# A change to a kernel

A Trainium2 kernel in raw Bass. Each change is traced through the code before it is run; then its result is given, and at the end why.

## The inputs

From the reference program:

~~~python
D_MODEL = 1024
BATCH = 1
SEQ = 512
DEPTH = 2
HEAD_DIM_ATTN = 64
N_HEADS_SB = 8
N_HEADS_DIL = 8
WIDTH_SB = N_HEADS_SB * HEAD_DIM_ATTN
WIDTH_DIL = N_HEADS_DIL * HEAD_DIM_ATTN
ATTN_WIDTH = WIDTH_SB + WIDTH_DIL
DIL_CONFIGS = ((128, 1), (512, 4), (2048, 16))
Q_BLOCK = 128
NUM_BUCKETS = 32
MAX_DISTANCE = 2048
N_HEADS_MLSTM = 8
HEAD_DIM_MLSTM = D_MODEL // N_HEADS_MLSTM
MLSTM_WIDTH = N_HEADS_MLSTM * HEAD_DIM_MLSTM
MLSTM_CHUNK = 128
CONV_WIDTH = 4
FORGET_BIAS_LO = 3.0
FORGET_BIAS_HI = 6.0
D_FF = 2816
N_EVEN = (DEPTH + 1) // 2
N_ODD = DEPTH // 2
EPS = 1e-6
RMS_EPS = 1e-6
LN_EPS = 1e-5
MIX_WIDTH = D_MODEL
POOL_WIDTH = MIX_WIDTH // 2
POOL_WINDOWS = (2, 4, 8, 16)
POOL_GROUPS = len(POOL_WINDOWS)
POOL_GROUP_DIM = POOL_WIDTH // POOL_GROUPS
SSM_WIDTH = MIX_WIDTH - POOL_WIDTH
SSM_GROUP_DIM = 16
SSM_GROUPS = SSM_WIDTH // SSM_GROUP_DIM
SSM_STATE = 64
DT_MIN = 0.001
DT_MAX = 0.1
CONV_CHANNELS = D_MODEL
CONV_KERNEL = 31
N_EVEN_2 = (DEPTH + 1) // 2
def setup_inputs(seed=0):
    out = dict(first_inputs(seed))
    for name, value in second_inputs(seed + 1).items():
        if name != "x":
            out[name + "_2"] = value
    return out
def setup_inputs(seed=0):
    import zlib
    import numpy as np
    out = dict(_drawn_inputs(seed))
    spreads = {}
    factors = {'mlstm_head_g': 21.919,
     'even_norm_2': 3.741,
     'pool_scale_2': 7.115,
     'ssm_log_dt_2': 41.688,
     'ssm_a_re_2': 64.0,
     'ssm_a_im_2': 37.752,
     'ssm_b_re_2': 55.376,
     'ssm_b_im_2': 50.432,
     'ssm_c_re_2': 54.648,
     'ssm_c_im_2': 51.72,
     'odd_norm_2': 4.361,
     'conv_b_2': 22.722,
     'conv_ln_g_2': 18.569,
     'conv_ln_b_2': 51.012}
    for name, (base, spread) in spreads.items():
        noise = np.random.default_rng([zlib.crc32(name.encode()), seed]).standard_normal(out[name].shape)
        drawn = base * np.exp(spread * noise) if base else spread * noise
        out[name] = jnp.asarray(drawn.astype(out[name].dtype))
    for name, factor in factors.items():
        out[name] = (out[name] * factor).astype(out[name].dtype)
    return out
~~~

## The kernel

This version passes the check below. Parts that the changes do not touch are left out, as marked.

~~~python
from contextlib import ExitStack
import numpy as np
import concourse.bass as bass
from concourse import mybir
F32 = mybir.dt.float32
F32R = mybir.dt.float32r
ALU = mybir.AluOpType
ACT = mybir.ActivationFunctionType
AX = mybir.AxisListType
P = 128
T = 512
D = 1024
KD = D // P
FF = 2816
KF = FF // P
# ... lines 16 to 20 left out
EPS_RMS = 1e-6
EPS_LN = 1e-5
CONV_K = 31
PAD = CONV_K - 1
# ... lines 25 to 33 left out
for _name, _kinds in (("ffn0", "f"), ("attn", "a"), ("ffn1", "f"), ("ffn2", "f"), ("mlstm", "m"),
                      ("ffn3", "f"), ("even", "e"), ("odd", "o")):
# ... lines 36 to 42 left out
BLK, TILE = {}, {}
_b = _t = 0
for _name, _n in SECTIONS:
    BLK[_name], TILE[_name] = _b, _t
    _b += _n
    _t += KD if _name.endswith(("dn", "glu")) else _n
NBLK = dict(SECTIONS)
BLOCKS = _b
SPLIT = {}
_c = 0
for _name, _n in (("ffn0", 8), ("attn", 8), ("ffn1", 8), ("ffn2", 8), ("mlstm", 8), ("ffn3", 8), ("even", 8),
# ... lines 54 to 61 stand in the diff
_c = 0
for _name, _n in (("norm_g", 96), ("even_norm", 8), ("odd_norm", 8), ("final_norm", 8), ("pool_scale", 4),
                  ("ssm_d", 4), ("conv_b", 8), ("ln_g", 8), ("ln_b", 8), ("head_g", 8), ("conv_w", 31 * 8),
                  ("mconv_w", 4 * 16), ("log_dt", 16), ("a_re", 16), ("a_im", 16), ("b_i", 1), ("b_f", 1)):
    VEC[_name] = _c
    _c += _n
NVEC = _c
GCOL = {"ffn0.pre": 0, "ffn0.post": 8, "attn.pre": 16, "attn.post": 24, "ffn1.pre": 32, "ffn1.post": 40,
# ... lines 70 to 75 left out
    return bass.AP(tensor=scratch.tensor, offset=scratch.offset + P - 1,
                   ap=[[w - 1, P], [STRIP_W, HEADS], [1, T]])
def build(nc, x_in, weights, vecs, consts, rel_bias, buckets, w_gates, pool_w, bst, cst, scratch, out):
    ctx = ExitStack()
    with ctx:
        def sem(name):
            return ctx.enter_context(nc.semaphore(name))
        def chunks(ap, n=None):
            return ap.rearrange("p (a n) -> p a n", n=n or T)
        def at(buf, i):
            return buf[:, bass.ds(i, 1), :].rearrange("p a n -> p (a n)")
        base = (nc.sbuf_base + 31) // 32 * 32
        X, XH, XL, HF, MIX = 0, 4096, 8192, 12288, 16384
# ... lines 89 to 94 left out
        xh = chunks(place("xh", XH, 4096, F32R)[:, :])
        xl = chunks(place("xl", XL, 4096, F32R)[:, :])
        xs = place("xs", XH, 8192)
        xh_f = xh.bitcast(F32)
        sq = chunks(xs[:, 0:4096])
        hf_f = place("hf", HF, 4096)
        hf = chunks(hf_f[:, :])
        mix = place("mix", MIX, 24576)
        hh = chunks(place("hh", MIX, KF * T, F32R)[:, :])
        hl = chunks(place("hl", MIX + KF * T, KF * T, F32R)[:, :])
        raw = chunks(place("raw", RAW, RING * SLOT)[:, :], SLOT)
        wh = chunks(place("wh", WH, 2 * SLOT, F32R)[:, :], SLOT)
        wl = chunks(place("wl", WL, 2 * SLOT, F32R)[:, :], SLOT)
        wh_f, hh_f = wh.bitcast(F32), hh.bitcast(F32)
        rest = [REST]
        def sb(name, cols):
            rest[0] += cols
            return place(name, rest[0] - cols, cols)
        cst_sb = sb("consts", NCONST)
# ... lines 114 to 119 stand in the diff
        sg = hf[:, 0:2, :]
        ht = hf[:, 2:4, :]
        ident = cst_sb[:, C_ID:C_ID + P]
# ... lines 123 to 128 stand in the diff
        qkT = chunks(region(0, 16 * T))
        va = chunks(region(8192, 4 * T))
        vd = chunks(region(10240, 4 * T))
        strip = chunks(region(12288, HEADS * T))
        mqk = chunks(region(0, 16 * T))
        mv = region(8192, 4 * D).rearrange("p (a n) -> p a n", n=D)
        sigo = chunks(region(12288, KD * T))
# ... lines 136 to 139 left out
        gpad = region(0, KD * (T + PAD)).rearrange("p (a n) -> p a n", n=T + PAD)
        cc = chunks(region(4608, KD * T))
        zz = chunks(region(8704, KD * T))
        banks = ctx.enter_context(nc.psum_tensor("banks", [P, 8, T], F32))
        lin = [banks[:, i, :] for i in range(4)]
        ps_n = banks[:, 7, :]
        w_loaded = [sem(f"w_loaded{i}") for i in range(RING)]
        blocks_done = sem("blocks_done")
        tiles_freed = sem("tiles_freed")
        gate_act = sem("gate_act")
# ... lines 150 to 156 stand in the diff
        scaled = sem("scaled")
        x_ready = sem("x_ready")
        prep = sem("prep")
        prep_act = sem("prep_act")
        prep_pe = sem("prep_pe")
# ... lines 162 to 166 left out
        pool_turn = sem("pool_turn")
        tab = sem("tab")
        w_hi = sem("w_hi")
        w_split = sem("w_split")
        t_ready = sem("t_ready")
        hi_ready = sem("hi_ready")
        h_hi = sem("h_hi")
        h_lo = sem("h_lo")
# ... lines 175 to 244 left out
        o_sig = sem("o_sig")
# ... lines 246 to 255 left out
        s_v = sem("s_v")
        s_y = sem("s_y")
        s_ych = sem("s_ych")
        s_ym = sem("s_ym")
# ... lines 260 to 265 stand in the diff
            return vec[:, col:col + 1]
        def high_part(act, name, s, k=0):
            if isinstance(k, int) and BLK[name] + k + s + 2 >= BLOCKS:
                return
            act.wait_ge(w_loaded[(s + 2) % RING], 16 * (BLK[name] // RING + (s + 2) // RING + 1) + 4 * k)
            act.wait_ge(blocks_done, BLK[name] + s + 1 + k)
            act.activation(wh[:, s % 2, :], raw[:, (s + 2) % RING, :], ACT.Copy).then_inc(w_hi, 1)
        def low_part(pool, name, s, k=0):
            if isinstance(k, int) and BLK[name] + k + s + 2 >= BLOCKS:
                return
            pool.wait_ge(w_hi, BLK[name] + s + 3 + k)
            pool.tensor_tensor(wl[:, s % 2, :], raw[:, (s + 2) % RING, :], wh_f[:, s % 2, :],
                               ALU.subtract).then_inc(w_split, 1)
        def first_parts(eng, low):
            for s in range(2):
                if low:
                    eng.wait_ge(w_hi, s + 1)
                    eng.tensor_tensor(wl[:, s, :], raw[:, s, :], wh_f[:, s, :], ALU.subtract).then_inc(w_split, 1)
                else:
                    eng.wait_ge(w_loaded[s], 16)
                    eng.activation(wh[:, s, :], raw[:, s, :], ACT.Copy).then_inc(w_hi, 1)
        def low_parts(pool, name):
            with pool.Fori(0, NBLK[name] // 4) as i:
                for s in range(4):
                    low_part(pool, name, s, 4 * i)
# ... lines 291 to 297 stand in the diff
                c = order[j] if order else j
                pool.wait_ge(hi_ready, SPLIT[key] + j + 1)
                pool.tensor_tensor(xl[:, c, :], (hf if src is None else src)[:, c, :], xh_f[:, c, :],
                                   ALU.subtract).then_inc(xn_ready, 1)
        DT, XR, PHI, R_, EM, SER, MASK, E1, SI, S2, CO, NR, NI, KRE, KIM, DEN, TA, TB = range(0, 288, 16)
        NMX, LSUM, RL = 288, 296, 304
# ... lines 304 to 310 left out
        def prep_tensor(pe):
            pe.wait_ge(prep, 2)
            for hh in range(HEADS):
                if hh >= 2:
                    pe.wait_ge(prep_act, hh - 1)
# ... lines 316 to 319 left out
        def prep_scalar(act):
# ... lines 321 to 326 left out
            act.activation(std[:, 0:1], vec[:, 0:1], ACT.Copy).then_inc(a_w, 1)
            act.activation(std[:, 1:2], vec[:, 0:1], ACT.Copy).then_inc(a_oev, 1)
            act.activation(std[:, 2:3], vec[:, 0:1], ACT.Copy).then_inc(a_oev2, 1)
            act.activation(std[:, 3:4], vec[:, 0:1], ACT.Copy).then_inc(a_tc, 1)
            act.activation(std[:, 4:5], vec[:, 0:1], ACT.Copy).then_inc(m_ebc, 1)
            act.activation(std[:, 5:6], vec[:, 0:1], ACT.Copy).then_inc(m_sqr, 1)
            act.activation(std[:, 6:7], vec[:, 0:1], ACT.Copy).then_inc(s_buc, 1)
            for hh in range(HEADS):
                act.wait_ge(prep_pe, hh + 1)
                act.activation(lines[:, hh, :].rearrange("p (a n) -> p a n", a=2),
                               banks[:, 2 * (hh % 2):2 * (hh % 2) + 2, 0:320], ACT.Copy).then_inc(prep_act, 1)
            act.wait_ge(prep_act, HEADS)
            act.dma_start(scratch, region(0, HEADS * STRIP_W)).then_inc(strip_out, 16)
# ... lines 340 to 343 left out
            act.activation(col(SI), col(PHI), ACT.Sin, scale=TWO_PI).then_inc(prep_exp, 1)
            act.activation(col(S2), col(PHI), ACT.Sin, scale=TWO_PI / 2).then_inc(prep_exp, 1)
        def prep_vector(dve):
            chain = [0]
            def link(ins):
                chain[0] += 1
                ins.then_inc(prep, 1)
                dve.wait_ge(prep, chain[0])
# ... lines 352 to 357 stand in the diff
            dve.memset(rstd[:, 2:3], 0.0).then_inc(m_p, 1)
            dve.memset(rstd[:, 3:4], 0.0).then_inc(m_dn, 1)
            dve.memset(rstd[:, 4:5], 0.0).then_inc(m_hid, 2)
            dve.memset(rstd[:, 5:6], 0.0).then_inc(s_rot, 2)
            dve.memset(rstd[:, 7:8], 0.0).then_inc(a_t, 2)
            dve.memset(rstd[:, 8:9], 0.0).then_inc(conv_act, 2)
            dve.memset(rstd[:, 11:12], 0.0).then_inc(h_lo, 2)
            dve.memset(rstd[:, 9:10], 0.0).then_inc(s_pr, 1)
            dve.memset(rstd[:, 10:11], 0.0).then_inc(s_ym, 1)
            dve.memset(rstd[:, 6:7], 0.0).then_inc(s_ych, 1)
# ... lines 368 to 379 left out
            tt(col(PHI), col(TA), col(TB), ALU.subtract).then_inc(prep_x, 1)
# ... lines 381 to 431 left out
        def attention_in_scalar(act):
            for c in range(16):
                high_part(act, "attn.qk", c % 4, c - c % 4)
                act.activation(qkT[:, c, :], lin[c % 4], ACT.Copy,
                               scale=0.125 if c // 4 % 2 == 0 else 1.0).then_inc(tiles_freed, 1)
# ... lines 437 to 465 left out
        def attention_tensor(pe):
            with pe.Fori(0, 4) as i:
                for e in range(2):
# ... lines 469 to 491 left out
                    for kb in range(4):
                        dst = zcols(kb)
# ... lines 494 to 524 left out
        def attention_scalar(act):
            with act.Fori(0, 4) as i:
                for e in range(2):
                    u = 2 * i + e
                    def exps(qb):
                        act.wait_ge(a_mx, 4 * u + qb + 1)
                        n = P * (qb + 1)
                        act.activation(ssb[qb % 2][:, 0:n], ssb[qb % 2][:, 0:n], ACT.Exp,
                                       bias=small[:, NMX + qb:NMX + qb + 1],
# ... lines 534 to 822 left out
        def tables_scalar(act, n):
            act.wait_ge(tab, n + 1)
            act.activation(at(sinT, n), at(sinT, n), ACT.Sin, scale=TWO_PI)
            act.activation(at(cosT, n), at(cosT, n), ACT.Sin, scale=TWO_PI).then_inc(tab_act, 1)
# ... lines 827 to 844 left out
        def even_tensor(pe):
# ... lines 846 to 875 left out
            pe.wait_ge(xn_ready, SPLIT["glu"] + 4)
            pe.wait_ge(tiles_freed, FREE0 + TILE["even.glu"])
            for b in range(4):
                pe.wait_ge(w_split, BLK["even.glu"] + b + 1)
                if b >= 2:
                    pe.wait_ge(tiles_freed, FREE0 + TILE["even.glu"] + 2 * b - 2)
                for vg in range(2):
                    for k in range(4):
                        last = product3(pe, lin[2 * (b % 2) + vg], b % 2, 4 * vg + k, xh[:, k, :], xl[:, k, :],
                                        k == 0, k == 3)
                last.then_inc(blocks_done, 1)
# ... lines 887 to 893 stand in the diff
            pe.wait_ge(tiles_freed, FREE0 + TILE["even.out"])
        def even_scalar(act):
            for lo, dst, func in ((0, uin, ACT.Copy), (8, zin, ACT.Silu)):
                with act.Fori(0, 2) as i:
                    for m in range(4):
                        high_part(act, "even.in", m, 4 * i + lo)
                        act.activation(at(dst, 4 * i + m), lin[m], func).then_inc(tiles_freed, 1)
                        tables_scalar(act, 4 * i + (lo + m))
            act.wait_ge(e_t, 1)
            for q in range(2):
                act.activation(bt[q], banks[:, 4 + q, :], ACT.Copy).then_inc(e_btc, 1)
            def take(c, j):
# ... lines 906 to 909 left out
                act.activation(bi[j % 2], banks[:, 5, :], ACT.Copy).then_inc(s_buc, 1)
# ... lines 911 to 916 left out
            for b in range(4):
                high_part(act, "even.glu", b)
                if b >= 2:
                    act.wait_ge(tiles_freed, FREE0 + TILE["even.glu"] + 2 * b - 2)
                act.activation(sig_e[b % 2], lin[2 * (b % 2) + 1], ACT.Sigmoid).then_inc(e_sig, 1)
# ... lines 922 to 925 left out
        def residual(dve, name):
            with dve.Fori(0, 2) as i:
                for m in range(4):
                    dve.wait_ge(blocks_done, BLK[name] + 4 * i + m + 1)
                    dve.tensor_tensor(at(x, 4 * i + m), at(x, 4 * i + m), lin[m], ALU.add).then_inc(tiles_freed, 1)
        def even_vector(dve):
# ... lines 932 to 942 left out
            tt(bb[0], bb[0], bb_t[0], ALU.subtract).then_inc(e_bb, 1)
            tt(bb[1], bb[1], bb_t[1], ALU.add).then_inc(e_bb, 1)
# ... lines 945 to 948 left out
            with dve.Fori(0, 4) as c:
                for j in range(4):
# ... lines 951 to 964 left out
                    tt(r3, r3, r2, ALU.subtract).then_inc(s_v, 1)
                    dve.wait_ge(s_v, 3 * n + 3)
                    dve.tensor_tensor_scan(yi, decay, r3, 0.0, ALU.mult, ALU.add).then_inc(s_y, 1)
                    dve.wait_ge(s_y, n + 1)
                dve.wait_ge(s_ym, 4 * c + 5)
                stt(at(uin, c), at(uin, c), vec[:, bass.ds(c + VEC["ssm_d"], 1)], banks[:, 6, :],
                    ALU.mult, ALU.add).then_inc(s_ych, 1)
            dve.wait_ge(s_ych, 5)
            dve.memset(small[:, 0:1], 0.0).then_inc(t_ready, 4)
            dve.wait_ge(s_ych, 5)
            steps = 0
            for g, w in enumerate((2, 4, 8, 16)):
                u_g = uin[:, 4 + g, :]
                src, k = u_g, 1
                while k < w:
                    dst = win[:, steps % 2, :]
                    dve.tensor_copy(dst[:, 0:k], src[:, 0:k])
                    tt(dst[:, k:T], src[:, k:T], src[:, 0:T - k], ALU.add).then_inc(e_win, 1)
# ... lines 983 to 989 left out
                tt(r_pool[g][:, 0:16], r_pool[g][:, 0:16], u_g[:, 0:16], ALU.subtract).then_inc(e_pool, 1)
            for b in range(4):
                dve.wait_ge(e_sig, b + 1)
                tt(hf[:, 4 + b, :], lin[2 * (b % 2)], sig_e[b % 2], ALU.mult).then_inc(tiles_freed, 2)
                dve.wait_ge(tiles_freed, FREE0 + TILE["even.glu"] + 2 * b + 2)
                tt(hf[:, 4 + b, :], hf[:, 4 + b, :], zin[:, 4 + b, :], ALU.mult).then_inc(t_ready, 1)
            for g in range(4):
                dve.wait_ge(e_pm, g + 1)
                c0 = VEC["pool_scale"] + g
                stt(hf[:, g, :], banks[:, 4 + g % 2, :], vec[:, c0:c0 + 1], zin[:, g, :],
                    ALU.mult, ALU.mult).then_inc(t_ready, 1)
            residual(dve, "even.out")
        def even_pool(pool):
            pool.wait_ge(xn_ready, SPLIT["even"] + 8)
            for dst, src in ((b_raw[0], bst[0]), (b_raw[1], bst[1]), (c_raw[0], cst[0]), (c_raw[1], cst[1])):
                pool.dma_start(dst, src).then_inc(e_loaded, 16)
# ... lines 1006 to 1021 left out
                    tt(pr[1], si, yi, ALU.mult)
                    tt(pr[2], si, yr, ALU.mult)
                    tt(pr[3], co, yi, ALU.mult).then_inc(s_pr, 1)
                pool.wait_ge(s_ym, 4 * c + 5)
            split_low(pool, "glu", 4, uin)
# ... lines 1027 to 1034 stand in the diff
                last = pe.matmul(banks[:, 6, :], ones, cc[:, c, :], start=(c == 0), stop=(c == KD - 1))
            last.then_inc(o_sum, 1)
            sumsq_of(pe, squares, 64)
            pe.wait_ge(xn_ready, SPLIT["odd.y"] + 8)
            pe.wait_ge(tiles_freed, FREE0 + TILE["odd.out"])
        def odd_scalar(act):
            with act.Fori(0, 4) as i:
# ... lines 1042 to 1049 stand in the diff
                    act.activation(at(zz, 4 * i + m), lin[m], ACT.Silu).then_inc(tiles_freed, 1)
            act.wait_ge(sumsq_ready, norm_no["odd.ln"])
# ... lines 1052 to 1060 stand in the diff
                act.activation(cc[:, c, :], cc[:, c, :], ACT.Silu, bias=vec[:, b:b + 1]).then_inc(o_s, 1)
            split_high(act, "odd.y")
            for s in range(NBLK["odd.out"]):
                high_part(act, "odd.out", s % 4, s - s % 4)
        def odd_vector(dve):
            ts, tt, stt = dve.tensor_scalar, dve.tensor_tensor, dve.scalar_tensor_tensor
            dve.memset(gpad[:, :, 0:PAD], 0.0).then_inc(o_v, 1)
            dve.wait_ge(o_v, 1)
# ... lines 1069 to 1079 stand in the diff
                       ALU.add).then_inc(o_v, 1)
                    for tap in range(1, CONV_K):
                        dve.wait_ge(o_v, (CONV_K - 1) * (2 * i + s) + tap + 1)
                        last = stt(c, g[:, tap:tap + T], w(tap), c, ALU.mult, ALU.add)
                        last.then_inc(o_v if tap < CONV_K - 1 else o_conv, 1)
            dve.wait_ge(o_sum, 1)
            ts(mean, banks[:, 6, :], 1.0 / D, None, ALU.mult).then_inc(o_cen, 1)
# ... lines 1087 to 1093 stand in the diff
            for c in range(KD):
# ... lines 1095 to 1107 stand in the diff
                last = pe.matmul(ps_n, ones, buf[:, c, :], start=(c == 0), stop=(c == KD - 1))
            last.then_inc(sumsq_ready, 1)
        def product3(pe, dst, q, t, in_hi, in_lo, first, last):
            cols = slice(t * P, (t + 1) * P)
            pe.matmul(dst, wh[:, q, cols], in_hi, start=first, stop=False)
            pe.matmul(dst, wl[:, q, cols], in_hi, start=False, stop=False)
            return pe.matmul(dst, wh[:, q, cols], in_lo, start=False, stop=last)
        def block_mm(pe, dst, q, hi, lo, n=KD, k0=0, total=KD):
            for k in range(n):
                last = product3(pe, dst, q, k, hi[:, k0 + k, :], lo[:, k0 + k, :], k0 + k == 0,
                                k0 + k == total - 1)
            last.then_inc(blocks_done, 1)
        block = ctx.enter_context(nc.Block())
        @block.sync
        def _(sp):
            for dst, src in ((cst_sb[:, :], consts), (vec[:, :], vecs), (x, x_in)):
                sp.dma_start(dst, src).then_inc(in_loaded, 16)
            def load(i, s):
                sp.dma_start(raw[:, s, :], weights[bass.ds(4 * i + s, 1)].rearrange("b p n -> (b p) n")
                             ).then_inc(w_loaded[s], 16)
            for s in range(RING):
                load(0, s)
            with sp.Fori(1, BLOCKS // RING) as i:
# ... lines 1131 to 1143 stand in the diff
                    for s in range(4):
                        pe.wait_ge(w_split, BLK[name] + s + 1 + 4 * i)
                        pe.wait_ge(tiles_freed, FREE0 + TILE[name] + 4 * i + s - 3)
                        block_mm(pe, lin[s], s % 2, xh, xl)
            def token_major(name):
                for half in range(2):
                    pe.wait_ge(tiles_freed, FREE0 + TILE[name] + 4 * half)
                    for b in range(4):
                        pe.wait_ge(w_split, BLK[name] + 4 * half + b + 1)
                        for kk in range(2):
                            k = 2 * b + kk
                            cols = slice(kk * T, (kk + 1) * T)
                            for t in range(4):
                                tok = slice(t * P, (t + 1) * P)
                                pe.matmul(lin[t], xh[:, k, tok], wh[:, b % 2, cols], start=(k == 0), stop=False)
                                pe.matmul(lin[t], xh[:, k, tok], wl[:, b % 2, cols], start=False, stop=False)
                                last = pe.matmul(lin[t], xl[:, k, tok], wh[:, b % 2, cols], start=False,
# ... lines 1161 to 1170 stand in the diff
                            pe.wait_ge(tiles_freed, FREE0 + TILE[gu] + 4 * i + s - 2)
                        block_mm(pe, lin[s], s % 2, xh, xl)
                pe.wait_ge(tiles_freed, FREE0 + TILE[dn_])
                pe.wait_ge(h_lo, 2 + KF * (idx + 1))
                with pe.Fori(0, 2) as i:
                    for m in range(4):
                        pe.wait_ge(tiles_freed, FREE0 + TILE[dn_] + 4 * i + m - 3)
                        k0 = 0
                        for j, n in enumerate(DN):
# ... lines 1180 to 1191 stand in the diff
            token_major("attn.v")
# ... lines 1193 to 1204 stand in the diff
            linear("mlstm.qk")
            token_major("mlstm.v")
            pe.wait_ge(tiles_freed, FREE0 + TILE["mlstm.o"])
# ... lines 1208 to 1236 stand in the diff
                    elif u <= 6:
# ... lines 1238 to 1339 stand in the diff
            pre("odd.pre")
            odd_vector(dve)
# ... lines 1342 to 1353 stand in the diff
                        low_part(pool, gu, 2 * s, 4 * i)
                        low_part(pool, gu, 2 * s + 1, 4 * i)
                        pool.wait_ge(h_hi, KF * idx + 2 * i + s + 1)
                        pool.sem_inc(pool_turn, 1)
# ... lines 1358 to 1382 stand in the diff
            low_parts(pool, "odd.in")
            split_low(pool, "odd.y")
            for s in range(NBLK["odd.out"]):
                low_part(pool, "odd.out", s % 4, s - s % 4)
# ... lines 1387 to 1407 left out
def kernel(**inputs):
# ... lines 1409 to 1418 left out
    def ffn(layer, j):
        w8.append(pairs(blocks(a["ffn_w_gate"][layer, j]), blocks(a["ffn_w_up"][layer, j])))
        down = np.zeros((KD, P, len(DN) * SLOT), np.float32)
        down[:, :, 0:FF] = blocks(a["ffn_w_down"][layer, j])
        w8.append(down.reshape(KD, P, len(DN), SLOT).transpose(0, 2, 1, 3).reshape(-1, P, SLOT))
# ... lines 1424 to 1492 left out
~~~

## The check

Each version is built for the chip and then run in the instruction-level simulator with its race detector on. The run must end, and the outputs must be finite and agree with the reference within bounds. A version can fail by a data race, a semaphore race, a deadlock, NaN or inf, wrong values, a read of memory that it has not written, or a refusal by the build. The simulator fills memory that was never written with NaN and refuses most reads of bytes that still belong to an earlier tile. The race detector takes semaphore waits and drains, with what follows from them, as order. Queue order serves between TensorE's matmuls and transposes, except in the row-tile case below; on another engine it does not order a compute instruction's write after an earlier compute instruction's read, whatever the distance. It also counts as data races, when nothing orders them, two engines on one PSUM bank and 32-partition quadrant, reads included; two matmuls from different row tiles of one tiling mode into one bank and quadrant; and two Pool instructions in which different Q7 cores both read or both write the same 16 partitions, the cores being counted from each operand's start partition. A wait on an engine's compute instruction covers its earlier compute instructions. Most reads of SBUF or PSUM bytes last written under another tensor's name are refused, padding included.

## Change 1, to the kernel above

~~~diff
--- before.py
+++ after.py
@@ -54,8 +54,15 @@
                   ("glu", 4), ("even.y", 8), ("odd", 8), ("odd.y", 8), ("final", 8)):
     SPLIT[_name] = _c
     _c += _n
+TNO = {}
+_c = 0
+for _name, _n in SPLIT.items():
+    TNO[_name] = _c
+    _c += 0 if _name.startswith("ffn") else 4 if _name == "glu" else 8
 NORMS = ["ffn0.pre", "ffn0.post", "attn.pre", "attn.post", "ffn1.pre", "ffn1.post", "ffn2.pre", "ffn2.post",
          "mlstm.pre", "mlstm.post", "ffn3.pre", "ffn3.post", "even.pre", "odd.pre", "odd.ln", "final"]
+ACC = {n: i for i, n in enumerate(n for n in NORMS if n != "odd.ln")}
+ACC_STEPS = KD + 1
 PRE = [n for n in NORMS if not n.endswith(("post", "ln"))]
 UPD = ["ffn0", "attn", "ffn1", "ffn2", "mlstm", "ffn3", "even", "odd"]
 VEC = {}
@@ -114,6 +121,7 @@
         vec = sb("vecs", (NVEC + 7) // 8 * 8)[:, 0:NVEC]
         rstd = sb("rstd", T)
         std = sb("std", T)
+        acc = sb("acc", T)
         small = sb("small", 320)
         wg = sb("wg", KD * 2 * HEADS)
         pw = sb("pw", T)
@@ -123,6 +131,7 @@
         negtri = cst_sb[:, C_TRI:C_TRI + P]
         ones = cst_sb[:, C_ONE:C_ONE + P]
         negones = sb("negones", P)
+        eps = sb("eps", 8)
         def region(start, n):
             return mix[:, start:start + n]
         mix_sq = chunks(region(0, KD * T))
@@ -150,7 +159,11 @@
         in_loaded = sem("in_loaded")
         squares = sem("squares")
         sumsq_ready = sem("sumsq_ready")
-        var_ready = sem("var_ready")
+        acc_ready = sem("acc_ready")
+        branch_sq = sem("branch_sq")
+        gate_scaled = sem("gate_scaled")
+        up_scaled = sem("up_scaled")
+        g_mul = sem("g_mul")
         std_ready = sem("std_ready")
         rstd_ready = sem("rstd_ready")
         xn_ready = sem("xn_ready")
@@ -260,6 +273,7 @@
         tab_v = sem("tab_v")
         norm_no = {n: i for i, n in enumerate(NORMS)}
         pre_no = {n: i for i, n in enumerate(PRE)}
+        POSTS = ["ffn0", "attn", "ffn1", "ffn2", "mlstm", "ffn3"]
         FREE0 = 4
         def g_of(name, c):
             col = GCOL[name] + c
@@ -291,7 +305,7 @@
         def split_high(act, key, n=KD, src=None, order=None):
             for j in range(n):
                 c = order[j] if order else j
-                act.wait_ge(t_ready, SPLIT[key] + j + 1)
+                act.wait_ge(t_ready, TNO[key] + j + 1)
                 act.activation(xh[:, c, :], (hf if src is None else src)[:, c, :], ACT.Copy).then_inc(hi_ready, 1)
         def split_low(pool, key, n=KD, src=None, order=None):
             for j in range(n):
@@ -352,6 +366,8 @@
             link(dve.memset(rb[NB_BUCKETS:LB, :], 1.0))
             dve.wait_ge(strip_line, 64)
             link(dve.tensor_copy(rb8[0:LB, :, :], rb[0:LB, :].unsqueeze(2).to_broadcast([LB, HEADS, P])))
+            dve.memset(eps[:, 0:1], EPS_RMS)
+            dve.memset(eps[:, 1:2], EPS_LN)
             dve.memset(negones[:, :], -1.0).then_inc(tiles_freed, FREE0)
             dve.memset(rstd[:, 0:1], 0.0).then_inc(a_sadd, 2)
             dve.memset(rstd[:, 1:2], 0.0).then_inc(m_dm, 1)
@@ -887,7 +903,7 @@
             for g in range(4):
                 pe.wait_ge(e_pool, g + 1)
                 if g >= 2:
-                    pe.wait_ge(t_ready, SPLIT["even.y"] + 4 + g - 1)
+                    pe.wait_ge(t_ready, TNO["even.y"] + 4 + g - 1)
                 pe.matmul(banks[:, 4 + g % 2, :], pw[:, P * g:P * (g + 1)], r_pool[g], start=True,
                           stop=True).then_inc(e_pm, 1)
             pe.wait_ge(xn_ready, SPLIT["even.y"] + 8)
@@ -1027,8 +1043,8 @@
             low_parts(pool, "even.glu")
             split_low(pool, "even.y", order=Y_ORDER)
             low_parts(pool, "even.out")
-        sig_o = [region(12800 + T * s, T) for s in range(2)]
-        mean = region(13824, T)
+        sig_o = chunks(region(12800, KD * T))
+        mean = region(16896, T)
         def odd_tensor(pe):
             for c in range(KD):
                 pe.wait_ge(o_conv, c + 1)
@@ -1042,8 +1058,9 @@
                 for s in range(2):
                     high_part(act, "odd.in", 2 * s, 4 * i)
                     high_part(act, "odd.in", 2 * s + 1, 4 * i)
-                    act.wait_ge(tiles_freed, FREE0 + TILE["odd.in"] + 4 * i + 2 * s - 2)
-                    act.activation(sig_o[s], lin[2 * s + 1], ACT.Sigmoid).then_inc(o_sig, 1)
+                    g = gpad[:, bass.ds(2 * i + s, 1), PAD:PAD + T].rearrange("p a n -> p (a n)")
+                    act.activation(g, lin[2 * s], ACT.Copy)
+                    act.activation(at(sig_o, 2 * i + s), lin[2 * s + 1], ACT.Sigmoid).then_inc(tiles_freed, 2)
             with act.Fori(0, 2) as i:
                 for m in range(4):
                     high_part(act, "odd.in", m, 4 * i + 16)
@@ -1052,9 +1069,7 @@
             for c in range(KD):
                 act.wait_ge(o_cen, c + 2)
                 act.activation(sq[:, c, :], cc[:, c, :], ACT.Square).then_inc(squares, 1)
-            n = norm_no["odd.ln"]
-            act.wait_ge(var_ready, n + 1)
-            act.activation(std[:, :], std[:, :], ACT.Sqrt).then_inc(std_ready, 1)
+            take_std(act, "odd.ln")
             for c in range(KD):
                 act.wait_ge(o_n, c + 1)
                 b = VEC["ln_b"] + c
@@ -1069,11 +1084,11 @@
             cw = VEC["conv_w"]
             with dve.Fori(0, 4) as i:
                 for s in range(2):
-                    dve.wait_ge(o_sig, 2 * i + s + 1)
+                    dve.wait_ge(tiles_freed, FREE0 + TILE["odd.in"] + 4 * i + 2 * s + 2)
                     g = gpad[:, bass.ds(2 * i + s, 1), :].rearrange("p a n -> p (a n)")
                     c = at(cc, 2 * i + s)
-                    tt(g[:, PAD:PAD + T], lin[2 * s], sig_o[s], ALU.mult).then_inc(tiles_freed, 2)
-                    dve.wait_ge(tiles_freed, FREE0 + TILE["odd.in"] + 4 * i + 2 * s + 2)
+                    tt(g[:, PAD:PAD + T], g[:, PAD:PAD + T], at(sig_o, 2 * i + s), ALU.mult).then_inc(g_mul, 1)
+                    dve.wait_ge(g_mul, 2 * i + s + 1)
                     def w(tap):
                         return vec[:, bass.ds(2 * CONV_K * i + (cw + CONV_K * s + tap), 1)]
                     ts(c, g[:, 0:T], w(0), vec[:, bass.ds(2 * i + (VEC["conv_b"] + s), 1)], ALU.mult,
@@ -1087,7 +1102,7 @@
             dve.wait_ge(o_cen, 1)
             for c in range(KD):
                 tt(cc[:, c, :], cc[:, c, :], mean, ALU.subtract).then_inc(o_cen, 1)
-            norm_stats(dve, "odd.ln", eps=EPS_LN)
+            norm_stats(dve, "odd.ln")
             for c in range(KD):
                 b = VEC["ln_g"] + c
                 stt(cc[:, c, :], cc[:, c, :], vec[:, b:b + 1], rstd[:, :], ALU.mult, ALU.mult).then_inc(o_n, 1)
@@ -1095,13 +1110,27 @@
                 dve.wait_ge(o_s, c + 1)
                 tt(hf[:, c, :], cc[:, c, :], zz[:, c, :], ALU.mult).then_inc(t_ready, 1)
             residual(dve, "odd.out")
-        def norm_stats(dve, name, scale=1.0 / D, eps=EPS_RMS):
+        def take_std(act, name):
             n = norm_no[name]
-            dve.wait_ge(sumsq_ready, n + 1)
-            dve.tensor_scalar(std[:, :], ps_n, scale, eps, ALU.mult, ALU.add).then_inc(var_ready, 1)
+            which = 1 if name == "odd.ln" else 0
+            act.wait_ge(sumsq_ready, n + 1)
+            act.activation(std[:, :], ps_n, ACT.Sqrt, bias=eps[:, which:which + 1],
+                           scale=1.0 / D).then_inc(std_ready, 1)
+        def norm_stats(dve, name):
+            n = norm_no[name]
             dve.wait_ge(std_ready, n + 1)
             dve.reciprocal(rstd[:, :], std[:, :]).then_inc(rstd_ready, 1)
             dve.wait_ge(rstd_ready, n + 1)
+        def acc_start(dve, name):
+            dve.memset(acc[:, :], 0.0).then_inc(acc_ready, 1)
+        def acc_add(dve, name, chunk, k):
+            dve.wait_ge(acc_ready, ACC_STEPS * ACC[name] + 1 + k)
+            dve.tensor_tensor(acc[:, :], acc[:, :], chunk, ALU.add).then_inc(acc_ready, 1)
+        def sum_acc(pe, name):
+            pe.wait_ge(acc_ready, ACC_STEPS * (ACC[name] + 1))
+            if norm_no[name] > 0:
+                pe.wait_ge(std_ready, norm_no[name])
+            pe.matmul(ps_n, ones, acc[:, :], start=True, stop=True).then_inc(sumsq_ready, 1)
         def sumsq_of(pe, signal, base, buf=sq):
             for c in range(KD):
                 pe.wait_ge(signal, base + c + 1)
@@ -1131,13 +1160,11 @@
                 for s in range(RING):
                     sp.wait_ge(w_split, 4 * i + s - 3)
                     load(i, s)
-            sp.wait_ge(t_ready, SPLIT["final"] + 8)
+            sp.wait_ge(t_ready, TNO["final"] + 8)
             sp.dma_start(out, hf).then_inc(out_done, 16)
             sp.wait_ge(out_done, 16)
         @block.tensor
         def _(pe):
-            def sumsq(name, signal, base, buf=sq):
-                sumsq_of(pe, signal, base, buf)
             def linear(name, lo=0, hi=None):
                 hi = NBLK[name] if hi is None else hi
                 with pe.Fori(lo // 4, hi // 4) as i:
@@ -1161,10 +1188,21 @@
                                                  stop=(k == 7))
                         last.then_inc(blocks_done, 1)
             def ffn(name, idx):
-                pe.wait_ge(xn_ready, SPLIT[name] + 8)
                 gu, dn_ = name + ".gu", name + ".dn"
                 pe.wait_ge(tiles_freed, FREE0 + TILE[gu])
-                with pe.Fori(0, KF // 2) as i:
+                pe.wait_ge(w_split, BLK[gu] + 2)
+                for k in range(KD):
+                    pe.wait_ge(xn_ready, SPLIT[name] + k + 1)
+                    for s in range(2):
+                        last = product3(pe, lin[s], s, k, xh[:, k, :], xl[:, k, :], k == 0, k == KD - 1)
+                        if k == KD - 1:
+                            last.then_inc(blocks_done, 1)
+                for s in (2, 3):
+                    pe.wait_ge(w_split, BLK[gu] + s + 1)
+                    block_mm(pe, lin[s], s % 2, xh, xl)
+                    if s == 2:
+                        sum_acc(pe, name + ".pre")
+                with pe.Fori(1, KF // 2) as i:
                     for s in range(4):
                         pe.wait_ge(w_split, BLK[gu] + s + 1 + 4 * i)
                         if s % 2 == 0:
@@ -1180,12 +1218,11 @@
                             pe.wait_ge(w_split, BLK[dn_] + 3 * m + j + 1 + 12 * i)
                             block_mm(pe, lin[m], (3 * m + j) % 2, hh, hl, n=n, k0=k0, total=KF)
                             k0 += n
-                sumsq(name + ".post", tiles_freed, FREE0 + TILE[dn_])
+                sum_acc(pe, name + ".post")
             pe.wait_ge(in_loaded, 48)
             prep_tensor(pe)
-            sumsq("ffn0.pre", squares, 0)
             ffn("ffn0", 0)
-            sumsq("attn.pre", squares, 8)
+            sum_acc(pe, "attn.pre")
             pe.wait_ge(xn_ready, SPLIT["attn"] + 8)
             pe.wait_ge(tiles_freed, FREE0 + TILE["attn.qk"])
             linear("attn.qk")
@@ -1193,12 +1230,10 @@
             attention_tensor(pe)
             pe.wait_ge(tiles_freed, FREE0 + TILE["attn.out"])
             linear("attn.out")
-            sumsq("attn.post", tiles_freed, FREE0 + TILE["attn.out"], mix_sq)
-            sumsq("ffn1.pre", squares, 16)
+            sum_acc(pe, "attn.post")
             ffn("ffn1", 1)
-            sumsq("ffn2.pre", squares, 24)
             ffn("ffn2", 2)
-            sumsq("mlstm.pre", squares, 32)
+            sum_acc(pe, "mlstm.pre")
             pe.wait_ge(xn_ready, SPLIT["mlstm"] + 8)
             pe.wait_ge(tiles_freed, FREE0 + TILE["mlstm.qk"])
             gates_tensor(pe)
@@ -1208,29 +1243,24 @@
             linear("mlstm.o")
             mlstm_tensor(pe)
             linear("mlstm.out")
-            sumsq("mlstm.post", tiles_freed, FREE0 + TILE["mlstm.out"], mix_sq)
-            sumsq("ffn3.pre", squares, 40)
+            sum_acc(pe, "mlstm.post")
             ffn("ffn3", 3)
-            sumsq("even.pre", squares, 48)
+            sum_acc(pe, "even.pre")
             pe.wait_ge(xn_ready, SPLIT["even"] + 8)
             pe.wait_ge(tiles_freed, FREE0 + TILE["even.in"])
             linear("even.in")
             even_tensor(pe)
             linear("even.out")
-            sumsq("odd.pre", squares, 56, hf)
+            sum_acc(pe, "odd.pre")
             pe.wait_ge(xn_ready, SPLIT["odd"] + 8)
             pe.wait_ge(tiles_freed, FREE0 + TILE["odd.in"])
-            linear("odd.in", 0, 16)
-            pe.wait_ge(tiles_freed, FREE0 + TILE["odd.in"] + 16)
-            linear("odd.in", 16, 24)
+            linear("odd.in")
             odd_tensor(pe)
             linear("odd.out")
-            sumsq("final", squares, 72, hf)
+            sum_acc(pe, "final")
         @block.scalar
         def _(act):
-            def square_x(u):
-                if u > 0:
-                    act.wait_ge(sumsq_ready, norm_no[PRE[u]])
+            def square_x(u, ffn_name=None):
                 for c in range(KD):
                     if u == 0:
                         act.wait_ge(in_loaded, 48)
@@ -1238,102 +1268,130 @@
                         act.wait_ge(x_ready, 8 * (u - 1) + c + 1)
                     else:
                         act.wait_ge(tiles_freed, FREE0 + TILE[("even.out", "odd.out")[u - 7]] + c + 1)
-                    act.activation((sq if u <= 6 else hf)[:, c, :], x[:, c, :], ACT.Square).then_inc(squares, 1)
-            def take_std(name):
-                n = norm_no[name]
-                act.wait_ge(var_ready, n + 1)
-                act.activation(std[:, :], std[:, :], ACT.Sqrt).then_inc(std_ready, 1)
+                    if ffn_name:
+                        act.activation(xh[:, c, :], x[:, c, :], ACT.Copy,
+                                       scale=g_of(ffn_name + ".pre", c)).then_inc(hi_ready, 1)
+                    act.activation(hf[:, c, :], x[:, c, :], ACT.Square).then_inc(squares, 1)
             def branch_out(name):
-                n = norm_no[name.split(".")[0] + ".post"]
-                act.wait_ge(sumsq_ready, n)
                 per = NBLK[name] // KD
                 dst = sq if per > 1 else mix_sq
                 with act.Fori(0, 2) as i:
                     for m in range(4):
                         for j in range(per):
                             high_part(act, name, per * m + j, 4 * per * i)
-                        act.activation(at(hf, 4 * i + m), lin[m], ACT.Copy)
-                        act.activation(at(dst, 4 * i + m), lin[m], ACT.Square).then_inc(tiles_freed, 1)
+                        act.activation(at(dst, 4 * i + m), lin[m], ACT.Square).then_inc(branch_sq, 1)
+                        act.activation(at(hf, 4 * i + m), lin[m], ACT.Copy).then_inc(tiles_freed, 1)
             def ffn(name, idx):
-                take_std(name + ".pre")
-                split_high(act, name)
+                take_std(act, name + ".pre")
                 gu = name + ".gu"
                 with act.Fori(0, KF // 2) as i:
                     for s in range(2):
                         high_part(act, gu, 2 * s, 4 * i)
-                        act.wait_ge(tiles_freed, FREE0 + TILE[gu] + 4 * i + 2 * s - 2)
-                        act.activation(sg[:, s, :], lin[2 * s], ACT.Silu).then_inc(gate_act, 1)
+                        act.wait_ge(gate_scaled, KF * idx + 2 * i + s + 1)
+                        act.activation(sg[:, s, :], sg[:, s, :], ACT.Silu).then_inc(gate_act, 1)
                         high_part(act, gu, 2 * s + 1, 4 * i)
                         act.wait_ge(tiles_freed, FREE0 + TILE[gu] + 4 * i + 2 * s + 2)
                         act.activation(at(hh, 2 * i + s), ht[:, s, :], ACT.Copy).then_inc(h_hi, 1)
                 branch_out(name + ".dn")
-                take_std(name + ".post")
+                take_std(act, name + ".post")
             prep_scalar(act)
-            square_x(0)
+            square_x(0, "ffn0")
             ffn("ffn0", 0)
             square_x(1)
-            take_std("attn.pre")
+            take_std(act, "attn.pre")
             split_high(act, "attn")
             attention_in_scalar(act)
             attention_scalar(act)
             branch_out("attn.out")
-            take_std("attn.post")
-            square_x(2)
+            take_std(act, "attn.post")
+            square_x(2, "ffn1")
             ffn("ffn1", 1)
-            square_x(3)
+            square_x(3, "ffn2")
             ffn("ffn2", 2)
             square_x(4)
-            take_std("mlstm.pre")
+            take_std(act, "mlstm.pre")
             split_high(act, "mlstm")
             mlstm_scalar(act)
             branch_out("mlstm.out")
-            take_std("mlstm.post")
-            square_x(5)
+            take_std(act, "mlstm.post")
+            square_x(5, "ffn3")
             ffn("ffn3", 3)
             square_x(6)
-            take_std("even.pre")
+            take_std(act, "even.pre")
             split_high(act, "even")
             even_scalar(act)
             square_x(7)
-            take_std("odd.pre")
+            take_std(act, "odd.pre")
             split_high(act, "odd")
             odd_scalar(act)
             square_x(8)
-            take_std("final")
+            take_std(act, "final")
         @block.vector
         def _(dve):
+            def sum_squares(name):
+                u = pre_no[name]
+                acc_start(dve, name)
+                for c in range(KD):
+                    dve.wait_ge(squares, 8 * u + (8 if name == "final" else 0) + c + 1)
+                    acc_add(dve, name, hf[:, c, :], c)
+                norm_stats(dve, name)
+            def branch_squares(name):
+                buf = sq if name.startswith("ffn") else mix_sq
+                acc_start(dve, name + ".post")
+                base = 8 * POSTS.index(name)
+                with dve.Fori(0, 2) as i:
+                    for m in range(4):
+                        dve.wait_ge(branch_sq, base + 4 * i + m + 1)
+                        acc_add(dve, name + ".post", at(buf, 4 * i + m), 4 * i + m)
             def pre(name):
-                norm_stats(dve, name)
+                sum_squares(name)
                 for c in range(KD):
                     dve.scalar_tensor_tensor(hf[:, c, :], x[:, c, :], g_of(name, c), rstd[:, :],
                                              ALU.mult, ALU.mult).then_inc(t_ready, 1)
-            def post(name):
+            LAG = 3
+            def low_x(dve, name, c):
+                dve.wait_ge(hi_ready, SPLIT[name] + c + 1)
+                dve.scalar_tensor_tensor(xl[:, c, :], x[:, c, :], g_of(name + ".pre", c), xh_f[:, c, :],
+                                         ALU.mult, ALU.subtract).then_inc(xn_ready, 1)
+            def post(name, next_ffn=None):
+                branch_squares(name)
                 norm_stats(dve, name + ".post")
-                for c in range(KD):
-                    dve.scalar_tensor_tensor(hf[:, c, :], hf[:, c, :], g_of(name + ".post", c), rstd[:, :],
-                                             ALU.mult, ALU.mult).then_inc(scaled, 1)
-            def ffn(name, idx):
-                pre(name + ".pre")
+                n = 8 * POSTS.index(name)
+                for c in range(KD + LAG):
+                    if c < KD:
+                        dve.scalar_tensor_tensor(hf[:, c, :], hf[:, c, :], g_of(name + ".post", c), rstd[:, :],
+                                                 ALU.mult, ALU.mult).then_inc(scaled, 1)
+                    if next_ffn and c >= LAG:
+                        low_x(dve, next_ffn, c - LAG)
+            def ffn(name, idx, next_ffn=None):
+                sum_squares(name + ".pre")
                 gu, dn = name + ".gu", name + ".dn"
                 with dve.Fori(0, KF // 2) as i:
                     for s in range(2):
+                        n = 2 * i + (KF * idx + s)
+                        dve.wait_ge(blocks_done, BLK[gu] + 4 * i + 2 * s + 1)
+                        dve.wait_ge(tiles_freed, FREE0 + TILE[gu] + 4 * i + 2 * s - 2)
+                        dve.tensor_tensor(sg[:, s, :], lin[2 * s], rstd[:, :], ALU.mult).then_inc(gate_scaled, 1)
                         dve.wait_ge(blocks_done, BLK[gu] + 4 * i + 2 * s + 2)
-                        dve.wait_ge(gate_act, KF * idx + 2 * i + s + 1)
-                        dve.wait_ge(h_lo, KF * idx + 2 * i + s + 1)
-                        dve.tensor_tensor(ht[:, s, :], sg[:, s, :], lin[2 * s + 1],
-                                          ALU.mult).then_inc(tiles_freed, 2)
-                post(name)
+                        dve.wait_ge(h_lo, n + 1)
+                        dve.tensor_tensor(ht[:, s, :], lin[2 * s + 1], rstd[:, :], ALU.mult).then_inc(up_scaled, 1)
+                        dve.wait_ge(gate_act, n + 1)
+                        dve.wait_ge(up_scaled, n + 1)
+                        dve.tensor_tensor(ht[:, s, :], ht[:, s, :], sg[:, s, :], ALU.mult).then_inc(tiles_freed, 2)
+                post(name, next_ffn)
             prep_vector(dve)
+            for c in range(KD):
+                low_x(dve, "ffn0", c)
             ffn("ffn0", 0)
             pre("attn.pre")
             attention_in_vector(dve)
             attention_vector(dve)
-            post("attn")
-            ffn("ffn1", 1)
+            post("attn", "ffn1")
+            ffn("ffn1", 1, "ffn2")
             ffn("ffn2", 2)
             pre("mlstm.pre")
             mlstm_vector(dve)
-            post("mlstm")
+            post("mlstm", "ffn3")
             ffn("ffn3", 3)
             pre("even.pre")
             even_vector(dve)
@@ -1342,12 +1400,12 @@
             pre("final")
         @block.gpsimd
         def _(pool):
-            def update(u, n_before):
+            def update(name):
+                n = 8 * POSTS.index(name)
                 for c in range(KD):
-                    pool.wait_ge(scaled, 8 * n_before + c + 1)
+                    pool.wait_ge(scaled, n + c + 1)
                     pool.tensor_tensor(x[:, c, :], x[:, c, :], hf[:, c, :], ALU.add).then_inc(x_ready, 1)
             def ffn(name, idx):
-                split_low(pool, name)
                 gu = name + ".gu"
                 with pool.Fori(0, KF // 2) as i:
                     for s in range(2):
@@ -1358,25 +1416,22 @@
                         pool.tensor_tensor(at(hl, 2 * i + s), ht[:, s, :], at(hh_f, 2 * i + s),
                                            ALU.subtract).then_inc(h_lo, 1)
                 low_parts(pool, name + ".dn")
+                update(name)
             first_parts(pool, True)
             ffn("ffn0", 0)
             pool.wait_ge(blocks_done, BLK["attn.qk"])
             pool.dma_start(strip, skewed(scratch)).then_inc(strip_in, 16)
-            update(0, 0)
             split_low(pool, "attn")
             attention_pool(pool)
             low_parts(pool, "attn.out")
-            update(1, 1)
+            update("attn")
             ffn("ffn1", 1)
-            update(2, 2)
             ffn("ffn2", 2)
-            update(3, 3)
             split_low(pool, "mlstm")
             mlstm_pool(pool)
             low_parts(pool, "mlstm.out")
-            update(4, 4)
+            update("mlstm")
             ffn("ffn3", 3)
-            update(5, 5)
             split_low(pool, "even")
             even_pool(pool)
             split_low(pool, "odd")
~~~

### Trace

1. The hunks in order.
   - `TNO`, `ACC`, `ACC_STEPS` = 9: new counts for `t_ready` and `acc_ready`.
   - New SBUF `acc` (512 columns) and `eps` (8 columns).
   - Semaphores: `var_ready` goes; `acc_ready`, `branch_sq`, `gate_scaled`, `up_scaled`, `g_mul` come.
   - `split_high`, the `even.y` wait on PE and the final store use `TNO`.
   - `prep_vector` writes `eps`.
   - Odd section: ACT copies `lin[2*s]` into `gpad`, `sig_o` holds eight chunks, `mean` moves to 16896, and DVE multiplies in SBUF.
   - Norms: squares are summed on DVE into `acc`, one `ones` matmul goes to bank 7, and ACT takes Sqrt from PSUM.
   - PE `ffn`: the first trip is peeled, with `sum_acc` after block 2.
   - ACT: `square_x` also writes `xh` for an ffn, and `ffn` opens with `take_std`.
   - DVE: `low_x` writes `xl`, and the gate and up values are scaled by `rstd`.
   - Pool: `update` moves into `ffn`, and `split_low` leaves it.

2. `TNO` run by hand: ffn0 0, attn 0, ffn1 8, ffn2 8, mlstm 8, ffn3 16, even 16, glu 24, even.y 28, odd 36, odd.y 44, final 52. The `t_ready` increments are 8 for attn, 8 mlstm, 8 even, 4 by the memset, 8 even.y, 8 odd, 8 odd.y, 8 final. They sum to 60 = 52 + 8, which the store awaits. The counts agree.

3. `squares`: `square_x(0..7)` gives 64, the odd layer norm 8 more, `square_x(8)` 80. `sum_squares("final")` has `u` = 8, so its base is 64 + 8 = 72. `sumsq_of(pe, squares, 64)` matches the middle. This closes.

4. `acc_ready`: one memset plus eight adds make nine per norm, with `ACC` skipping `odd.ln`. For ffn0.pre the adds wait 1..8 and `sum_acc` waits 9. Could the next memset overwrite `acc` while PE reads it? `norm_stats` makes DVE wait for `std_ready`, which follows the matmul by way of `sumsq_ready`. The write is ordered.

5. `eps`: two DVE memsets carry no increment, but the following `negones` memset raises `tiles_freed`, and ACT's first read comes after a PE signal derived from later DVE work on `acc`. A wait on a later DVE instruction covers them.

6. `xn_ready` is now raised by both DVE (`low_x`) and Pool (`split_low`). At ffn0 DVE raises 1..8. Pool's attn increments wait for `hi_ready` 9, which follows `t_ready` 1 from DVE, later than its own `low_x`. The two increments are ordered.

7. Next, the start of ffn0, where `sum_acc` sits in the middle of the block stream. `BLK["ffn0.gu"]` is 0 if it is the first section; the argument needs only the offset from `BLK[gu]`. PE runs:
   `pe.wait_ge(w_split, BLK[gu] + 2)`
   then blocks 0 and 1 for k = 0..7, each raising `blocks_done` at k = 7. `w_split` 2 comes from `first_parts`, which splits raw slots 0 and 1 into `wh[0]`, `wh[1]` and `wl[0]`, `wl[1]`. `xn_ready` 1..8 comes from `low_x`, fed by `square_x(0, "ffn0")`. So `blocks_done` reaches 2.

8. PE goes on:
   `for s in (2, 3): pe.wait_ge(w_split, BLK[gu] + s + 1)`
   At s = 2 this asks for `w_split` ≥ 3. Only after it and `block_mm` does `if s == 2: sum_acc(pe, name + ".pre")` run, which raises `sumsq_ready` to 1.

9. Who raises `w_split` to 3? `low_part(pool, gu, 0, 0)` does, after `pool.wait_ge(w_hi, BLK[name] + s + 3 + k)`, here `w_hi` ≥ 3. `first_parts` raises `w_hi` only to 2. The third comes from `high_part(act, gu, 0, 0)`, whose target is `raw[:, 2]` into `wh[:, 0]`, with the wait `blocks_done` ≥ 1, already met.

10. Where is that `high_part` on ACT? `prep_scalar`, then `square_x(0, "ffn0")`, which holds only Copy to `xh` and Square to `hf`, then `ffn("ffn0", 0)`:
    `take_std(act, name + ".pre")`
    `with act.Fori(0, KF // 2) as i: for s in range(2): high_part(act, gu, 2 * s, 4 * i)`
    `take_std` begins with `act.wait_ge(sumsq_ready, n + 1)`, n = 0. ACT's queue is in order, and the Trainium skill states that ScalarE's queue is strict FIFO, so `high_part` cannot pass this wait.

11. Does anything else raise `sumsq_ready`? Its increments are in `sum_acc` and `sumsq_of`, both on PE, and the first on PE is the one after block 2; the former `sumsq("ffn0.pre", squares, 0)` ahead of `ffn` is removed. PE waits for `w_split` 3, Pool for `w_hi` 3, ACT for `sumsq_ready` 1, which PE has yet to issue. That is a closed cycle.

12. Could an unseen line have advanced `w_hi`? The prep priming lines that are left out could only matter by raising `w_hi` or `w_split`, but every printed wait counts blocks exactly: `low_part` asks for `BLK + s + 3 + k`, and the load loop uses `w_split` as a count of freed slots. An extra increment would let those pass before the data exists. For a later ffn the preceding section's `high_part` calls also end at `w_hi` = `BLK[gu]` + 2, so the cycle would recur there.

13. The remaining places, briefly. DVE at this moment waits in `norm_stats` for `std_ready` 1, also fed by ACT, so it cannot break the cycle. The odd section's `tiles_freed` counts of 2 per pair and `g_mul` counts 1..8 agree; `sig_o` spans 12800..16895 and `mean` starts at 16896. Bank 7 is written only after `std_ready` of the preceding norm. SBUF grows by 520 columns, 2080 bytes; the total cannot be formed from the printed lines.

14. Weighing: before ffn0's block 2 no unordered access appears in the new code, and steps 2 to 6 close. The cycle of steps 8 to 11 holds on every schedule and is met in the first feed-forward. The forecast is that PE, Pool, ACT and DVE stop there and the run does not end.

Verdict before the run: it deadlocks (chance of passing: 3 in 100).

### Result

The version deadlocked.

~~~text
DeadlockException: Deadlock detected!
simulate(): machine quiescent with 43 timeline(s) still parked — deadlock:
  core 0 I-11171: parked on SemWait { wait: SyncWait { sync_type: semaphore, id: 131, ant_name: Some("w_split"), wait_mode: sem_ge_reg, wait_value: None, wait_reg: Some("SP_tmp_105") }, receive_overhead_ns: 0 }
  core 0 I-213: parked on SemWait { wait: SyncWait { sync_type: semaphore, id: 131, ant_name: Some("w_split"), wait_mode: sem_ge_imm, wait_value: Some(3), wait_reg: None }, receive_overhead_ns: 29 }
~~~

## Trying a fix

Steps 8 to 11 found this fault. The immediate wait for `w_split` 3 is PE's wait at s = 2. The register wait `SP_tmp_105` is likely SP's refill wait. `sum_acc` must precede block 2's wait; all ffn calls share that code. The list of 43 timelines is cut.

~~~diff
--- before.py
+++ after.py
@@ -1198,9 +1198,8 @@
                         if k == KD - 1:
                             last.then_inc(blocks_done, 1)
+                sum_acc(pe, name + ".pre")
                 for s in (2, 3):
                     pe.wait_ge(w_split, BLK[gu] + s + 1)
                     block_mm(pe, lin[s], s % 2, xh, xl)
-                    if s == 2:
-                        sum_acc(pe, name + ".pre")
                 with pe.Fori(1, KF // 2) as i:
                     for s in range(4):
~~~

After blocks 0 and 1, `sum_acc` needs only `acc_ready` and the previous `std_ready`, neither fed by block 2. ACT then passes `take_std`, raises `w_hi` to 3, and Pool raises `w_split` to 3. Block 3 needs `gate_scaled`, which DVE raises from block 0. Counts and space are unchanged. The remaining risk is a race or wrong value later in the rewritten sections, which the early stop hid; the printed orders traced for it close. Chance of passing: 77 in 100.

The patched version passed the check.

The run confirms that the cycle is gone in every feed-forward and that no second fault lay behind it in the simulator; the patched version was not run on a chip. The patch cures the fault. It gives up running block 2 ahead of the `ones` matmul: PE now waits for `acc_ready` after block 1. Issuing `high_part` for slot 0 before ACT's `take_std` is another place to mend. The try's sentence that `sum_acc` must precede block 2's wait is therefore too strong: that holds only while ACT keeps its order.

## Why change 1 failed

A wait in an in-order queue can be met only by an increment that does not depend on anything queued behind that wait, on any engine. The rule follows from the code's in-order waits. Before the change, `sumsq("ffn0.pre", squares, 0)` preceded `ffn`, so the increment of `sumsq_ready` that ACT awaited by way of DVE's `var_ready` needed no block of that feed-forward. A chip would hang too: the Trainium skill names unsatisfiable semaphore waits as a usual cause of hangs.

The trace in hindsight. Steps 8 to 11 decided it, and they hold. Recounted: `TNO["final"]` 52 plus 8 gives 60, `squares` reaches 80, `acc_ready` takes nine per norm, and 520 columns are 2080 bytes. The patched version passed, so these counts and the space fit.

The failing run settles step 12's doubt about hidden extra increments, since `w_split` had not reached 3. Its claim for later feed-forwards was not run by itself, as the first one already stopped; the patched version moves `sum_acc` in the code that all of them share. Step 13's bank 7 remark leans on left-out attention lines, and `sumsq_of` has no printed `std_ready` wait; its order comes through `squares`. Step 11 left out the sync engine, whose refill likely starves on the same count.

To carry over. When a reduction that another engine awaits is moved behind a later block in the matmul queue, follow that block's operand semaphores back through every engine, and check that none of their producers is queued behind the wait on the reduction.
